# A change to a kernel

A Trainium2 kernel in Tile. Each change is traced through the code before it is run; then its result is given, and at the end why.

## The inputs

From the reference program:

~~~python
D_MODEL = 1024
BATCH = 1
SEQ = 1024
DEPTH = 1
GRID_W = 64
NA_HEAD_DIM = 64
NA_WIDTH = D_MODEL // 2
NA_HEADS = NA_WIDTH // NA_HEAD_DIM
NA_KH = 8
NA_KW = 16
GLA_HEADS = 4
GLA_VAL_WIDTH = D_MODEL - NA_WIDTH
GLA_DV = GLA_VAL_WIDTH // GLA_HEADS
GLA_DK = GLA_DV // 2
GLA_KEY_WIDTH = GLA_HEADS * GLA_DK
GLA_GATE_RANK = 16
GLA_GATE_NORM = 16.0
GLA_CHUNK = 64
D_MIX = NA_WIDTH + GLA_VAL_WIDTH
D_FF = 4 * D_MODEL
IN_SPLITS = [NA_WIDTH, NA_WIDTH, NA_WIDTH,
             GLA_KEY_WIDTH, GLA_KEY_WIDTH, GLA_VAL_WIDTH, GLA_VAL_WIDTH,
             GLA_GATE_RANK, GLA_GATE_RANK]
D_IN = sum(IN_SPLITS)
EPS = 1e-6
kernel_name = "hybrid_natten_gla_encoder_block"
_drawn_inputs = setup_inputs
def setup_inputs(seed: int = 0) -> dict:
    key = jax.random.key(seed)
    ks = jax.random.split(key, 16)
    nrm = lambda k, shape, s: jax.random.normal(k, shape, jnp.float32) * s
    L = DEPTH
    return {
        "x": nrm(ks[0], (BATCH, SEQ, D_MODEL), 1.0),
        "ln_mix_g": 1.0 + nrm(ks[1], (L, D_MODEL), 0.02),
        "w_in": nrm(ks[2], (L, D_MODEL, D_IN), D_MODEL ** -0.5),
        "na_rpb": nrm(ks[3], (L, NA_HEADS, 2 * NA_KH - 1, 2 * NA_KW - 1), 0.02),
        "gla_gate_up_fwd": nrm(ks[4], (L, GLA_GATE_RANK, GLA_KEY_WIDTH), GLA_GATE_RANK ** -0.5),
        "gla_gate_bias_fwd": nrm(ks[5], (L, GLA_KEY_WIDTH), 0.1),
        "gla_gate_up_bwd": nrm(ks[6], (L, GLA_GATE_RANK, GLA_KEY_WIDTH), GLA_GATE_RANK ** -0.5),
        "gla_gate_bias_bwd": nrm(ks[7], (L, GLA_KEY_WIDTH), 0.1),
        "gla_norm_g": 1.0 + nrm(ks[8], (L, GLA_DV), 0.02),
        "w_out": nrm(ks[9], (L, D_MIX, D_MODEL), D_MIX ** -0.5),
        "ln_ff_g": 1.0 + nrm(ks[10], (L, D_MODEL), 0.02),
        "w_ff1": nrm(ks[11], (L, D_MODEL, D_FF), D_MODEL ** -0.5),
        "w_ff2": nrm(ks[12], (L, D_FF, D_MODEL), D_FF ** -0.5),
        "ln_final_g": 1.0 + nrm(ks[13], (D_MODEL,), 0.02),
    }
def setup_inputs(seed=0):
    import zlib
    import numpy as np
    out = dict(_drawn_inputs(seed))
    spreads = {}
    factors = {'ln_mix_g': 2.951,
     'na_rpb': 41.136,
     'gla_gate_bias_fwd': 4.035,
     'gla_gate_bias_bwd': 4.263,
     'gla_norm_g': 6.445,
     'ln_ff_g': 10.278,
     'ln_final_g': 7.498}
    for name, (base, spread) in spreads.items():
        noise = np.random.default_rng([zlib.crc32(name.encode()), seed]).standard_normal(out[name].shape)
        drawn = base * np.exp(spread * noise) if base else spread * noise
        out[name] = __import__('jax').numpy.asarray(drawn.astype(out[name].dtype))
    for name, factor in factors.items():
        out[name] = (out[name] * factor).astype(out[name].dtype)
    return out
~~~

## The kernel

This version passes the check below. Lines that stand in the diff are not repeated here, as marked.

~~~python
from contextlib import ExitStack
import numpy as np
import concourse.bass as bass
import concourse.tile as tile
from concourse import mybir
from concourse._compat import with_exitstack
from concourse.masks import make_identity
F32 = mybir.dt.float32
F32R = mybir.dt.float32r
U32 = mybir.dt.uint32
AF = mybir.ActivationFunctionType
ALU = mybir.AluOpType
PSUM = bass.MemoryType.PSUM
DRAM = bass.MemoryType.DRAM
P = 128
D = 1024
T = 1024
H = 512
NK = D // P
ROWS, COLS = 16, 64
NB = 8
CW = 8
NH = 8
GH = 4
CH = 64
NCH = T // CH
FF = 4096
FCH = 4
EPS = 1e-6
LNSH = 2.0 ** -44
NEG = -1.0e36
@with_exitstack
def block_kernel(ctx, tc, xT, g_mix, w_in, w_z, rpb, na_mask, gu, gb, g_gla, sel_f, sel_b,
                 rst, w_out, g_ff, w1, w2, g_fin, out):
    nc = tc.nc
    V, S, PE, DMA, G = nc.vector, nc.scalar, nc.tensor, nc.sync, nc.gpsimd
    L = "left"
    R = "right"
    pool = lambda name, side, bufs=1: tc.tile_pool(name=name, bufs=bufs, side=side)
    ps = ctx.enter_context(tc.tile_pool(name="ps", bufs=2, space=PSUM))
    dr = ctx.enter_context(tc.tile_pool(name="dr", bufs=1, space=DRAM))
    cst = ctx.enter_context(pool("cst", L))
    stg = ctx.enter_context(pool("stg", L, 2))
    def bank(tag, name):
        return ps.tile([P, H], F32, tag=tag, name=name)
    ident = cst.tile([P, P], F32, tag="ident", name="ident")
    make_identity(nc, ident)
    ones = cst.tile([P, P], F32, tag="ones", name="ones")
    V.memset(ones, 1.0)
    gmix = cst.tile([P, NK], F32, tag="gmix", name="gmix")
    gff = cst.tile([P, NK], F32, tag="gff", name="gff")
# ... lines 52 to 88 stand in the diff
    yg_pool = ctx.enter_context(ExitStack())
    yg_p = yg_pool.enter_context(pool("yg", L))
    yg = [yg_p.tile([P, T], F32, tag=f"yg{h}", name=f"yg{h}") for h in range(GH)]
    n_stack = ExitStack()
# ... lines 93 to 179 stand in the diff
                S.copy(vt[:, hf * 4:(hf + 1) * 4, :], tb.rearrange("p (a b) -> p a b", a=4))
            proj(4 + h, ev)
        def gla_r(h):
# ... lines 183 to 229 stand in the diff
                for i in range(4):
                    j = hf * 4 + i
                    PE.transpose(tb[:, i * P:(i + 1) * P], kD[:, j * P:(j + 1) * P], ident)
                S.copy(kt[:, hf * 4:(hf + 1) * 4, :], tb.rearrange("p (a b) -> p a b", a=4))
            st = gp.tile([P, NCH, P], F32, tag="st", name=f"st{h}")
            G.memset(st[0:64, 0, :], 0.0)
            G.memset(st[64:128, NCH - 1, :], 0.0)
            for hf in range(2):
                cb = [bank("s", f"c{h}_{hf}_{i}") for i in range(2)]
                for i in range(8):
                    n = hf * 8 + i
                    o = 64 * (n % 2)
                    PE.matmul(cb[n % 2][:, (i // 2) * P:(i // 2 + 1) * P],
                              kt[o:o + 64, n // 2, :], vtok[h][o:o + 64, n // 2, :],
                              start=True, stop=True)
                for par in range(2):
                    src = cb[par].rearrange("p (a b) -> p a b", a=4)
                    n0 = hf * 8 + par
                    k = 4 if n0 + 7 < NCH else 3
# ... lines 249 to 254 stand in the diff
                j = NCH - 1 - i
                V.scalar_tensor_tensor(st[64:128, j - 1, :], st[64:128, j, :], dec[64:128, j:j + 1],
                                       st[64:128, j - 1, :], op0=ALU.mult, op1=ALU.add)
            for hf in range(2):
                ob = bank("o", f"o{h}_{hf}")
                a = [bank("s", f"a{h}_{hf}_{i}") for i in range(2)]
                for i in range(4):
                    j = hf * 4 + i
                    for dr_ in range(2):
                        o = 64 * dr_
# ... lines 265 to 272 stand in the diff
                              start=i == 0, stop=False, skip_group_check=True)
                for i in range(8):
                    n = hf * 8 + i
                    PE.matmul(ob[:, i * CH:(i + 1) * CH], st[:, n, :], qD[:, n * CH:(n + 1) * CH],
                              start=False, stop=i == 7, skip_group_check=True)
                c = slice(hf * H, (hf + 1) * H)
                sq = gp.tile([P, H], F32, tag="g0", name="osq", bufs=2)
                S.activation(sq, ob, AF.Square)
# ... lines 281 to 319 stand in the diff
                V.scalar_tensor_tensor(bt[:, i, :], bt[:, i, :], 8.0, msk, op0=ALU.mult, op1=ALU.add)
            return bt
        for p in range(NH // 2):
            def perm(t, hf):
                return t.rearrange("p (b r c) -> p b r c", b=NB, r=ROWS)[:, :, hf * 8:(hf + 1) * 8, :]
            def nat(d):
                return d.rearrange("p (r b c) -> p b r c", r=8, b=NB)
            parts = []
            for nm, blk in (("q", 12 + p), ("k", 16 + p)):
# ... lines 329 to 342 stand in the diff
                    j = 4 * g + i
                    PE.transpose(tb[:, i * P:(i + 1) * P], vT[:, j * P:(j + 1) * P], ident)
                src = tb.rearrange("p (a h d) -> p a h d", a=4, h=2)
                hi = vhl[:, 4 * g:4 * g + 4, :, 0:64]
                S.copy(hi, src)
                V.tensor_tensor(vhl[:, 4 * g:4 * g + 4, :, 64:128], src, hi.bitcast(F32), op=ALU.subtract)
            bt = bias_for(p)
            pt = [[ap.tile([P, 3, 3, P], F32R, tag=f"pt{i}{j}", name=f"pt{p}{i}{j}") for j in range(2)]
                  for i in range(2)]
            ob = {}
            def pv(i, kt):
                q0, q1 = max(kt - 1, 0), min(kt + 1, NB - 1)
                for part in range(2):
                    for bk in range(q0 // 4, q1 // 4 + 1):
                        a, b = max(q0, 4 * bk), min(q1, 4 * bk + 3)
                        new = (i, bk) not in ob
                        if new:
                            ob[i, bk] = bank("o", f"no{p}_{i}_{bk}")
                        PE.matmul(ob[i, bk][:, (a % 4) * P:(b % 4 + 1) * P],
                                  vhl[:, kt, i, :],
                                  pt[i][part][:, kt % 3, a - kt + 1:b - kt + 2, :],
                                  start=new, stop=part == 1 and kt == min(4 * bk + 4, NB - 1),
                                  skip_group_check=True)
            def evac_o(i, bk):
                o = ob[i, bk]
                tmp = ap.tile([64, H], F32, tag="otmp", name="otmp")
                S.copy(tmp, o[64:128, :])
                dst = yn[p][i * 64:(i + 1) * 64, :].rearrange("p (r b c) -> p b r c", r=ROWS, b=NB)
                pr = lambda t: t.rearrange("p (b r c) -> p b r c", b=4, r=ROWS)
                V.tensor_tensor(dst[:, 4 * bk:4 * bk + 4], pr(o[0:64, :]), pr(tmp), op=ALU.add)
            for b in range(NB):
                k0, k1 = max(b - 1, 0), min(b + 1, NB - 1)
                nk = k1 - k0 + 1
                n = nk * P
                boff = 384 if b == 0 else 640 if b == NB - 1 else 0
                sc = [bank("s", f"sc{p}_{b}_{i}") for i in range(2)]
                for j, (a, k) in enumerate(((qh, kh), (qh, kl), (ql, kh))):
                    for i in range(2):
                        o = slice(i * 64, (i + 1) * 64)
                        PE.matmul(sc[i][:, :n], a[o, b * P:(b + 1) * P], k[o, k0 * P:(k1 + 1) * P],
                                  start=j == 0, stop=j == 2)
                sm = ap.tile([P, 2, 3], F32, tag="sm", name="sm", bufs=4)
                for i in range(2):
                    x = ap.tile([P, 384], F32, tag="x", name="xsc", bufs=4)
                    V.tensor_tensor_reduce(x[:, :n], sc[i][:, :n], bt[:, i, boff:boff + n], -0.125, 3.0e38,
                                           op0=ALU.add, op1=ALU.min, accum_out=sm[:, i, 0:1])
                    S.activation(x[:, :n], x[:, :n], AF.Exp, scale=-1.0, bias=sm[:, i, 0:1],
                                 accum_out=sm[:, i, 1:2])
                    V.reciprocal(sm[:, i, 2:3], sm[:, i, 1:2])
                    V.tensor_scalar(x[:, :n], x[:, :n], sm[:, i, 2:3], None, op0=ALU.mult)
                    tb = bank("t", f"pt{p}_{b}_{i}")
                    for j in range(nk):
                        PE.transpose(tb[:, j * P:(j + 1) * P], x[:, j * P:(j + 1) * P], ident)
                    runs = []
                    for j in range(nk):
                        kt = k0 + j
                        off = (kt % 3) * 3 + b - kt + 1
                        if runs and runs[-1][1] + 2 == off:
                            runs[-1][1] = off
                            runs[-1][3] += 1
                        else:
                            runs.append([off, off, j, 1])
                    flat = [t.rearrange("p a b c -> p (a b) c") for t in pt[i]]
                    for o0, o1, j, m in runs:
                        src = tb[:, j * P:(j + m) * P].rearrange("p (a b) -> p a b", a=m)
                        hi = flat[0][:, o0:o1 + 1:2, :]
                        S.copy(hi, src)
                        V.tensor_tensor(flat[1][:, o0:o1 + 1:2, :], src, hi.bitcast(F32), op=ALU.subtract)
                    done = [b - 1] if b < NB - 1 else [b - 1, b]
                    for kt in done:
                        if kt >= 0:
                            pv(i, kt)
                            if kt == 4:
# ... lines 416 to 458 stand in the diff
        us = {}
        def ff1(c):
            for j in range(FCH):
                wh, wl = weights(w1[c * FCH + j])
                uh = up.tile([P, T], F32R, tag="uh", name="uh", bufs=2 * FCH)
                ul = up.tile([P, T], F32R, tag="ul", name="ul", bufs=2 * FCH)
                us[c, j] = (uh, ul)
# ... lines 466 to 513 stand in the diff
    col = lambda g: np.ascontiguousarray(np.asarray(g).reshape(NK, P).T)
    def blocks(w):
        n = w.shape[1] // P
        return np.ascontiguousarray(
            w.reshape(NK, P, n, P).transpose(2, 1, 0, 3).reshape(n, P, D))
    w = np.asarray(w_in)[0]
    order = np.concatenate([np.arange(1536, 3072), np.arange(0, 1536)])
# ... lines 521 to 528 stand in the diff
                         np.asarray(gla_gate_bias_bwd)[0].reshape(GH, 64).T], axis=0)
    qr, qc = np.divmod(np.arange(P), CW)
    r0 = np.clip(qr - 4, 0, ROWS - 8)
    kr, kc = np.divmod(np.arange(P), CW)
    rowok = (kr[None] >= r0[:, None]) & (kr[None] < r0[:, None] + 8)
    msk = np.zeros((P, 7, P), bool)
    for s, (dl, lo, hi) in enumerate([(0, qc, qc + 16), (1, qc, qc + 16), (2, qc, qc + 16),
                                      (1, 8 + 0 * qc, 24 + 0 * qc), (2, 8 + 0 * qc, 24 + 0 * qc),
                                      (0, 0 * qc, 16 + 0 * qc), (1, 0 * qc, 16 + 0 * qc)]):
        j = 8 * dl + kc[None]
        msk[:, s] = rowok & (j >= lo[:, None]) & (j < hi[:, None])
    tok = np.arange(P)
# ... lines 541 to 547 stand in the diff
    return dict(
        xT=np.ascontiguousarray(np.asarray(x)[0].T.reshape(NK, P, T).transpose(1, 0, 2)),
        g_mix=col(ln_mix_g),
        w_in=blocks(w[:, order]),
# ... lines 552 to 561 stand in the diff
        w2=np.ascontiguousarray(w2b.reshape(nchunk * NK // 2, P, D)),
        g_fin=col(ln_final_g),
    )
_ORDER = ["xT", "g_mix", "w_in", "w_z", "rpb", "na_mask", "gu", "gb", "g_gla", "sel_f", "sel_b",
          "rst", "w_out", "g_ff", "w1", "w2", "g_fin"]
def kernel(**inputs):
    import concourse.bacc as _bacc
    from concourse.bass_utils import run_bass_kernel_spmd as _run
    host = _layout(**inputs)
    nc = _bacc.Bacc("TRN2", target_bir_lowering=False, num_devices=1)
    arrays, args = {}, []
    for name in _ORDER:
        a = host[name]
        arrays[f"in_{name}"] = a
        args.append(nc.dram_tensor(f"in_{name}", a.shape, mybir.dt.from_np(a.dtype),
                                   kind="ExternalInput").ap())
    args.append(nc.dram_tensor("out_0", (P, NK, T), F32, kind="ExternalOutput").ap())
    with tile.TileContext(nc) as tc:
        block_kernel(tc, *args)
    r = _run(nc, [arrays], core_ids=[0])
    got = r.results[0]["out_0"]
    return np.ascontiguousarray(got.transpose(2, 1, 0).reshape(1, T, D))
~~~

## The check

Each version is built for the chip and then run in the instruction-level simulator with its race detector on. The run must end, and the outputs must be finite and agree with the reference within bounds. A version can fail by a data race, a semaphore race, a deadlock, NaN or inf, wrong values, a read of memory that it has not written, or a refusal by the build. The simulator fills memory that was never written with NaN and refuses most reads of bytes that still belong to an earlier tile. Tile gives a tile its slot at its first write; tiles of one tag take their slots in the order in which the code first writes them, while other ready work may be reordered; a deadlock over slots is found when the kernel is built. The race detector takes semaphore waits and drains, with what follows from them, as order. Queue order serves between TensorE's matmuls and transposes, except in the row-tile case below; on another engine it does not order a compute instruction's write after an earlier compute instruction's read, whatever the distance. It also counts as data races, when nothing orders them, two engines on one PSUM bank and 32-partition quadrant, reads included; two matmuls from different row tiles of one tiling mode into one bank and quadrant; and two Pool instructions in which different Q7 cores both read or both write the same 16 partitions, the cores being counted from each operand's start partition. A wait on an engine's compute instruction covers its earlier compute instructions. Most reads of SBUF or PSUM bytes last written under another tensor's name are refused, padding included.

## Change 1, to the kernel above

~~~diff
--- before.py
+++ after.py
@@ -52,37 +52,45 @@
     gfin = cst.tile([P, NK], F32, tag="gfin", name="gfin")
     ggla = cst.tile([P, 1], F32, tag="ggla", name="ggla")
     gbs = cst.tile([P, GH], F32, tag="gbs", name="gbs")
-    for t, a in ((gmix, g_mix), (gff, g_ff), (gfin, g_fin), (ggla, g_gla), (gbs, gb)):
+    S.dma_start(gmix, g_mix)
+    for t, a in ((gff, g_ff), (gfin, g_fin), (ggla, g_gla), (gbs, gb)):
         G.dma_start(t, a)
+    gbn = cst.tile([P, GH], F32, tag="gbn", name="gbn")
+    G.tensor_scalar(gbn, gbs, -1.0, None, op0=ALU.mult)
     epsb = cst.tile([P, 1], F32, tag="epsb", name="epsb")
     V.memset(epsb, EPS * LNSH)
+    epsn = cst.tile([P, 1], F32, tag="epsn", name="epsn")
+    V.memset(epsn, -0.5 * EPS)
     expb = cst.tile([P, 1], F32, tag="expb", name="expb")
     V.memset(expb, float(0.5 * np.log(LNSH)))
     S.preload_act_table_set("natural_log_exp_and_others")
-    def weights(block, tag=""):
+    def weights(block):
         wf = stg.tile([P, D], F32, tag="wf", name="wf")
         DMA.dma_start(wf, block)
+        return split(wf)
+    def split(wf):
         wh = stg.tile([P, D], F32R, tag="wh", name="wh", bufs=3)
         wl = stg.tile([P, D], F32R, tag="wl", name="wl", bufs=3)
         S.copy(wh, wf)
         V.tensor_tensor(wl, wf, wh.bitcast(F32), op=ALU.subtract)
         return wh, wl
-    def product(dst, wh, wl, xh, xl, n=NK, first=True, last=True, woff=0):
-        for k in range(n):
+    def product(dst, wh, wl, xh, xl, ks=range(NK), woff=0):
+        for k in ks:
             a = wh[:, woff + k * P: woff + (k + 1) * P]
             b = wl[:, woff + k * P: woff + (k + 1) * P]
             h, l = xh(k), xl(k)
-            PE.matmul(dst, a, h, start=first and k == 0, stop=False)
+            PE.matmul(dst, a, h, start=k == ks[0], stop=False)
             PE.matmul(dst, a, l, start=False, stop=False)
-            PE.matmul(dst, b, h, start=False, stop=last and k == n - 1)
-    def rstd_from(v, scale, wk, tag, n, tmp=None, bufs=1):
-        y = wk.tile([P, n], F32, tag=tag + "y", name=tag + "y")
+            PE.matmul(dst, b, h, start=False, stop=k == ks[-1])
+    def rstd_from(v, scale, wk, tag, n, tmp=None, bufs=1, y=None):
+        if y is None:
+            y = wk.tile([P, n], F32, tag=tag + "y", name=tag + "y")
         t = wk.tile([P, n], F32, tag=tmp or tag + "t", name=tag + "t", bufs=bufs)
         S.activation(t, v, AF.Ln, bias=epsb[:, 0:1], scale=scale * LNSH)
         S.activation(y, t, AF.Exp, bias=expb[:, 0:1], scale=-0.5)
         u = wk.tile([P, n], F32, tag=tmp or tag + "u", name=tag + "u", bufs=bufs)
-        V.tensor_scalar(u, v, -0.5 * scale, -0.5 * EPS, op0=ALU.mult, op1=ALU.add)
-        V.tensor_tensor(t, y, y, op=ALU.mult)
+        S.activation(u, v, AF.Identity, bias=epsn[:, 0:1], scale=-0.5 * scale)
+        S.activation(t, y, AF.Square)
         V.tensor_tensor(t, t, u, op=ALU.mult)
         V.scalar_tensor_tensor(y, t, 1.5, y, op0=ALU.add, op1=ALU.mult)
         return y
@@ -93,87 +101,131 @@
     n_p = n_stack.enter_context(pool("nT", R))
     nh = n_p.tile([P, NK, T], F32R, tag="nh", name="nh")
     nl = n_p.tile([P, NK, T], F32R, tag="nl", name="nl")
+    rms = n_p.tile([P, T], F32, tag="rms", name="rms")
+    def proj_mm(d, wh, wl, c0, n, first):
+        c = slice(c0, c0 + n)
+        product(d[:, c0 % H:c0 % H + n], wh, wl, lambda k: nh[:, k, c], lambda k: nl[:, k, c])
+    def proj(blk, evac, w=None, tag="mm", step=H):
+        wh, wl = w or weights(w_in[blk])
+        for hf in range(2):
+            d = bank(tag, f"proj{blk}_{hf}")
+            for c0 in range(hf * H, (hf + 1) * H, step):
+                proj_mm(d, wh, wl, c0, step, c0 == hf * H)
+            evac(hf, d)
+    gla_stack = ExitStack()
+    g0 = gla_stack.enter_context(pool("gla0", R))
+    zT = g0.tile([P, T], F32R, tag="zT", name="zT")
+    guh = g0.tile([P, GH * P], F32R, tag="guh", name="guh")
+    gul = g0.tile([P, GH * P], F32R, tag="gul", name="gul")
+    rsts = g0.tile([P, H], F32, tag="rsts", name="rsts")
+    wf0 = []
     Q = 256
-    with pool("x", R, 2) as xp:
-        for q in range(T // Q):
+    with pool("x", R) as xp:
+        xq = []
+        wzf = xp.tile([P, NK, 32], F32, tag="wzf", name="wzf")
+        wz = xp.tile([P, NK, P], F32R, tag="wz", name="wz")
+        V.memset(wz.bitcast(U32), 0)
+        guf = xp.tile([P, GH * P], F32, tag="guf", name="guf")
+        def load_x(q):
+            xs = xp.tile([P, NK, Q], F32, tag="xs", name="xs", bufs=4)
+            for k in range(0, NK, 4):
+                DMA.dma_start(xs[:, k:k + 4, :], xT[:, k:k + 4, q * Q:(q + 1) * Q])
+            xq.append(xs)
+        def load_w(blk):
+            wf = stg.tile([P, D], F32, tag="wf", name="wf")
+            DMA.dma_start(wf, w_in[blk])
+            wf0.append(wf)
+        def do_x(q):
             sl = slice(q * Q, (q + 1) * Q)
-            xs = xp.tile([P, NK, Q], F32, tag="xs", name="xs")
+            xs = xq[q]
+            for k in range(NK):
+                S.activation(nh[:, k, sl], xs[:, k, :], AF.Copy, scale=gmix[:, k:k + 1])
+                V.scalar_tensor_tensor(nl[:, k, sl], xs[:, k, :], gmix[:, k:k + 1],
+                                       nh[:, k, sl].bitcast(F32), op0=ALU.mult, op1=ALU.subtract)
+        def do_norm(q):
+            sl = slice(q * Q, (q + 1) * Q)
+            sq = xq[q]
             for k in range(0, NK, 4):
-                DMA.dma_start(xs[:, k:k + 4, :], xT[:, k:k + 4, sl])
-            sq = xp.tile([P, NK, Q], F32, tag="sq", name="sq")
-            for k in range(0, NK, 4):
-                S.activation(sq[:, k:k + 4, :], xs[:, k:k + 4, :], AF.Square)
+                S.activation(sq[:, k:k + 4, :], sq[:, k:k + 4, :], AF.Square)
             V.tensor_tensor(sq[:, 0:4, :], sq[:, 0:4, :], sq[:, 4:8, :], op=ALU.add)
             V.tensor_tensor(sq[:, 0:2, :], sq[:, 0:2, :], sq[:, 2:4, :], op=ALU.add)
             V.tensor_tensor(sq[:, 0, :], sq[:, 0, :], sq[:, 1, :], op=ALU.add)
-            v = bank("o", "ssq")
+            v = bank("t", "ssq")
             PE.matmul(v[:, :Q], ones, sq[:, 0, :], start=True, stop=True)
-            r = rstd_from(v[:, :Q], 1.0 / D, xp, "n", Q)
-            for k in range(NK):
-                V.scalar_tensor_tensor(xs[:, k, :], xs[:, k, :], gmix[:, k:k + 1], r,
-                                       op0=ALU.mult, op1=ALU.mult)
-            for k in range(0, NK, 4):
-                S.copy(nh[:, k:k + 4, sl], xs[:, k:k + 4, :])
-                V.tensor_tensor(nl[:, k:k + 4, sl], xs[:, k:k + 4, :],
-                                nh[:, k:k + 4, sl].bitcast(F32), op=ALU.subtract)
-    def proj(blk, evac):
-        wh, wl = weights(w_in[blk])
+            rstd_from(v[:, :Q], 1.0 / D, xp, "n", Q, y=rms[:, sl])
+        DMA.dma_start(wzf, w_z)
+        load_x(0)
+        load_w(0)
+        load_x(1)
+        load_w(2)
+        load_x(2)
+        load_x(3)
+        S.copy(wz[:, :, 0:32], wzf)
+        V.tensor_tensor(wz[:, :, 32:64], wzf, wz[:, :, 0:32].bitcast(F32), op=ALU.subtract)
+        do_x(0)
+        w_q0 = split(wf0[0])
+        do_x(1)
+        w_k0 = split(wf0[1])
+        do_x(2)
+        do_x(3)
+        for q in range(4):
+            do_norm(q)
+        G.dma_start(guf, gu)
+        G.dma_start(rsts, rst)
+        S.copy(guh, guf)
+        V.tensor_tensor(gul, guf, guh.bitcast(F32), op=ALU.subtract)
         for hf in range(2):
             c = slice(hf * H, (hf + 1) * H)
-            d = bank("mm", f"proj{blk}_{hf}")
-            product(d, wh, wl, lambda k: nh[:, k, c], lambda k: nl[:, k, c])
-            evac(hf, d)
+            d = bank("mm", f"z{hf}")
+            for c0 in range(hf * H, (hf + 1) * H, Q):
+                o = d[:, c0 % H:c0 % H + Q]
+                for k in range(NK):
+                    PE.matmul(o, wz[:, k, :], nh[:, k, c0:c0 + Q], start=k == 0, stop=False)
+                    PE.matmul(o, wz[:, k, :], nl[:, k, c0:c0 + Q], start=False, stop=k == NK - 1)
+            zf = xp.tile([64, H], F32, tag="zf", name="zf")
+            V.tensor_tensor(zf, d[0:64, :], rms[0:64, c], op=ALU.mult)
+            S.copy(zT[0:64, c], zf)
+            V.tensor_tensor(zT[64:128, c], zf, zT[0:64, c].bitcast(F32), op=ALU.subtract)
     with pool("gla", R) as gp:
-        zT = gp.tile([64, T], F32, tag="zT", name="zT")
-        gus = gp.tile([64, GH * P], F32, tag="gus", name="gus")
-        G.dma_start(gus, gu)
-        rsts = gp.tile([P, H], F32, tag="rsts", name="rsts")
-        G.dma_start(rsts, rst)
-        selF = gp.tile([P, 4, P], F32, tag="selF", name="selF")
-        selB = gp.tile([P, 4, P], F32, tag="selB", name="selB")
+        selF = gp.tile([P, 1, P], F32, tag="selF", name="selF")
+        selB = gp.tile([P, 1, P], F32, tag="selB", name="selB")
         G.dma_start(selF, sel_f)
         G.dma_start(selB, sel_b)
         asb = [gp.tile([P, 4, P], F32, tag=f"asb{i}", name=f"asb{i}") for i in range(2)]
         for a in asb:
             G.memset(a, 0.0)
-        wzf = gp.tile([P, NK, 32], F32, tag="wzf", name="wzf")
-        DMA.dma_start(wzf, w_z)
-        wz = gp.tile([P, NK, P], F32R, tag="wz", name="wz")
-        V.memset(wz.bitcast(U32), 0)
-        S.copy(wz[:, :, 0:32], wzf)
-        V.tensor_tensor(wz[:, :, 32:64], wzf, wz[:, :, 0:32].bitcast(F32), op=ALU.subtract)
-        for hf in range(2):
-            c = slice(hf * H, (hf + 1) * H)
-            d = bank("mm", f"z{hf}")
-            for k in range(NK):
-                PE.matmul(d, wz[:, k, :], nh[:, k, c], start=k == 0, stop=False)
-                PE.matmul(d, wz[:, k, :], nl[:, k, c], start=False, stop=k == NK - 1)
-            S.copy(zT[:, c], d[0:64, :])
+        rpb1 = dr.tile([CW, NH, 3, 31, CW], F32, tag="rpb1", name="rpb1")
+        rpb2 = dr.tile([P, NH, 3, P], F32, tag="rpb2", name="rpb2")
+        for c in range(CW):
+            for dl in range(3):
+                o = 8 * dl + 7 - c
+                G.dma_start(rpb1[c, :, dl, :, :], rpb[:, :, o:o + CW])
+        for r in range(ROWS):
+            G.dma_start(rpb2[r * CW:(r + 1) * CW].rearrange("c h d a -> c (h d) a"),
+                        rpb1[:, :, :, 15 - r:31 - r, :].rearrange("c h d a b -> c (h d) (a b)"))
         qd, kd = {}, {}
-        def gla_qk(g):
-            for (dic, blk, sc) in ((qd, g, 0.125), (kd, 2 + g, 1.0)):
+        def gla_qk(g, wq=None, wk=None, **kw):
+            for (dic, blk, sc, w) in ((qd, g, 0.125, wq), (kd, 2 + g, 1.0, wk)):
+                t = "q" if dic is qd else "k"
                 for i in range(2):
-                    t = "q" if dic is qd else "k"
-                    dic[2 * g + i] = gp.tile([P, T], F32, tag=f"{t}d{i}", name=f"{t}d{2*g+i}")
+                    dic[2 * g + i] = g0.tile([P, T], F32, tag=f"{t}d{i}", name=f"{t}d{2*g+i}")
                 def ev(hf, d, dic=dic, sc=sc):
                     c = slice(hf * H, (hf + 1) * H)
                     for i in range(2):
                         dst = dic[2 * g + i]
-                        src = d[i * 64:(i + 1) * 64, :]
-                        if sc != 1.0:
-                            S.mul(dst[0:64, c], src, sc)
-                            S.mul(dst[64:128, c], src, sc)
-                        else:
-                            V.tensor_copy(dst[0:64, c], src)
-                            V.tensor_copy(dst[64:128, c], src)
-                proj(blk, ev)
+                        a, b = (slice(0, 64), slice(64, 128))[::1 - 2 * i]
+                        V.scalar_tensor_tensor(dst[a, c], d[a, :], sc, rms[a, c],
+                                               op0=ALU.mult, op1=ALU.mult)
+                        S.copy(dst[b, c], dst[a, c])
+                proj(blk, ev, w, tag="so"[dic is kd] if wq else "mm", **kw)
         vtok = {}
+        gated, normed = set(), set()
         def gla_v(h):
             vt = gp.tile([P, NCH // 2, P], F32, tag="vtok", name=f"vtok{h}", bufs=2)
             vtok[h] = vt
             def ev(hf, d):
-                tmp = gp.tile([P, H], F32, tag="vtmp", name="vtmp", bufs=2)
-                S.copy(tmp, d)
+                tmp = gp.tile([P, H], F32, tag="g1", name="vtmp", bufs=2)
+                V.tensor_tensor(tmp, d, rms[:, hf * H:(hf + 1) * H], op=ALU.mult)
                 tb = bank("t", f"vt{h}_{hf}")
                 for i in range(4):
                     PE.transpose(tb[:, i * P:(i + 1) * P], tmp[:, i * P:(i + 1) * P], ident)
@@ -183,47 +235,49 @@
             def ev(hf, d):
                 c = slice(hf * H, (hf + 1) * H)
                 t = gp.tile([P, H], F32, tag="g0", name="rt", bufs=2)
-                S.activation(t, d, AF.Abs)
+                m = gp.tile([P, H], F32, tag="g1", name="rm", bufs=2)
+                V.tensor_tensor(m, d, rms[:, c], op=ALU.mult)
+                S.activation(t, m, AF.Abs)
                 S.activation(t, t, AF.Exp, scale=-1.0)
                 S.activation(t, t, AF.Ln, bias=1.0)
-                V.scalar_tensor_tensor(t, d, 0.0, t, op0=ALU.min, op1=ALU.subtract)
+                V.scalar_tensor_tensor(t, m, 0.0, t, op0=ALU.min, op1=ALU.subtract)
                 S.activation(t, t, AF.Exp)
-                V.scalar_tensor_tensor(yg[h][:, c], d, ggla[:, 0:1], t, op0=ALU.mult, op1=ALU.mult)
+                dst = t if h in normed else yg[h][:, c]
+                V.scalar_tensor_tensor(dst, m, ggla[:, 0:1], t, op0=ALU.mult, op1=ALU.mult)
+                if h in normed:
+                    V.tensor_tensor(yg[h][:, c], yg[h][:, c], t, op=ALU.mult)
             proj(8 + h, ev)
-        def gla_head(h):
+            gated.add(h)
+        keep = {}
+        def gla_gates(h):
             b = gp.tile([P, T], F32, tag="b", name=f"b{h}")
             for hf in range(2):
                 c = slice(hf * H, (hf + 1) * H)
                 d = bank("s", f"la{h}_{hf}")
-                PE.matmul(d, gus[:, h * P:(h + 1) * P], zT[:, c], start=True, stop=True)
+                PE.matmul(d, guh[:, h * P:(h + 1) * P], zT[:, c], start=True, stop=False)
+                PE.matmul(d, gul[:, h * P:(h + 1) * P], zT[:, c], start=False, stop=True)
                 t = gp.tile([P, H], F32, tag="g0", name="lt", bufs=2)
+                m = gp.tile([P, H], F32, tag="g1", name="lm", bufs=2)
                 S.activation(t, d, AF.Abs, bias=gbs[:, h:h + 1])
+                S.activation(m, d, AF.Relu, bias=gbn[:, h:h + 1], scale=-1.0)
                 S.activation(t, t, AF.Exp, scale=-1.0)
                 S.activation(t, t, AF.Ln, bias=1.0)
-                m = gp.tile([P, H], F32, tag="g1", name="lm", bufs=2)
-                V.tensor_scalar(m, d, gbs[:, h:h + 1], 0.0, op0=ALU.add, op1=ALU.min)
-                V.tensor_tensor(m, m, t, op=ALU.subtract)
+                V.tensor_tensor(m, m, t, op=ALU.add)
                 V.tensor_tensor_scan(b[0:64, c], rsts[0:64, :], m[0:64, :], 0.0,
                                      op0=ALU.mult, op1=ALU.add)
                 V.tensor_tensor_scan(b[64:128, c][:, ::-1], rsts[64:128, ::-1], m[64:128, ::-1],
                                      0.0, op0=ALU.mult, op1=ALU.add)
             b3 = b.rearrange("p (n c) -> p n c", c=CH)
-            qD = gp.tile([P, T], F32, tag="qD", name=f"qD{h}")
-            kI = gp.tile([P, T], F32, tag="kI", name=f"kI{h}")
             kD = gp.tile([P, T], F32, tag="kD", name=f"kD{h}")
-            dec = gp.tile([P, NCH], F32, tag="dec", name=f"dec{h}")
-            kD3 = kD.rearrange("p (n c) -> p n c", c=CH)
+            dec = gp.tile([P, NCH], F32, tag="dec", name=f"dec{h}", bufs=2)
+            bl = gp.tile([P, NCH], F32, tag="bl", name=f"bl{h}")
             for (lo, hi, e) in ((0, 64, CH - 1), (64, 128, 0)):
-                last = b3[lo:hi, :, e:e + 1]
-                S.activation(dec[lo:hi, :], last.rearrange("p n c -> p (n c)"), AF.Exp, scale=1.0 / 16)
-                V.tensor_tensor(kD3[lo:hi], last.to_broadcast([64, NCH, CH]), b3[lo:hi],
-                                op=ALU.subtract)
-            S.activation(kD, kD, AF.Exp, scale=1.0 / 16)
+                S.mul(bl[lo:hi, :], b3[lo:hi, :, e], -1.0 / 16)
+            S.activation(dec, bl, AF.Exp)
+            for n in range(NCH):
+                c = slice(n * CH, (n + 1) * CH)
+                S.activation(kD[:, c], b[:, c], AF.Exp, scale=1.0 / 16, bias=bl[:, n:n + 1])
             V.tensor_tensor(kD, kD, kd[h], op=ALU.mult)
-            S.activation(qD, b, AF.Exp, scale=1.0 / 16)
-            V.tensor_tensor(qD, qD, qd[h], op=ALU.mult)
-            S.activation(kI, b, AF.Exp, scale=-1.0 / 16)
-            V.tensor_tensor(kI, kI, kd[h], op=ALU.mult)
             kt = gp.tile([P, NCH // 2, P], F32, tag="kt", name=f"kt{h}")
             for hf in range(2):
                 tb = bank("t", f"kt{h}_{hf}")
@@ -249,6 +303,15 @@
                     S.copy(st[0:64, n0 + 1:n0 + 2 * k:2, :], src[0:64, 0:k, :])
                     k = 0 if n0 > 0 else 1
                     S.copy(st[64:128, n0 - 1 + 2 * k:n0 + 6:2, :], src[64:128, k:4, :])
+            qD = gp.tile([P, T], F32, tag="qD", name=f"qD{h}", bufs=2)
+            kI = gp.tile([P, T], F32, tag="kI", name=f"kI{h}", bufs=2)
+            S.activation(qD, b, AF.Exp, scale=-1.0 / 16)
+            V.tensor_tensor(qD, qD, qd[h], op=ALU.mult)
+            S.activation(kI, b, AF.Exp, scale=1.0 / 16)
+            V.tensor_tensor(kI, kI, kd[h], op=ALU.mult)
+            keep[h] = (dec, st, qD, kI)
+        def gla_out(h):
+            dec, st, qD, kI = keep[h]
             for i in range(1, NCH - 1):
                 V.scalar_tensor_tensor(st[0:64, i + 1, :], st[0:64, i, :], dec[0:64, i:i + 1],
                                        st[0:64, i + 1, :], op0=ALU.mult, op1=ALU.add)
@@ -265,8 +328,9 @@
                         PE.matmul(a[dr_][:, i * P:(i + 1) * P], kI[o:o + 64, j * P:(j + 1) * P],
                                   qD[o:o + 64, j * P:(j + 1) * P], start=True, stop=True)
                 ab = asb[hf]
-                V.copy_predicated(ab, selF.bitcast(U32), a[0].rearrange("p (a b) -> p a b", a=4))
-                V.copy_predicated(ab, selB.bitcast(U32), a[1].rearrange("p (a b) -> p a b", a=4))
+                for sel, src in ((selF, a[0]), (selB, a[1])):
+                    V.copy_predicated(ab, sel.bitcast(U32).to_broadcast([P, 4, P]),
+                                      src.rearrange("p (a b) -> p a b", a=4))
                 for i in range(4):
                     j = hf * 4 + i
                     PE.matmul(ob[:, i * P:(i + 1) * P], vtok[h][:, j, :], ab[:, i, :],
@@ -281,39 +345,38 @@
                 v = bank("t", f"ov{h}_{hf}")
                 PE.matmul(v, ones, sq, start=True, stop=True)
                 r = rstd_from(v, 1.0 / P, gp, "n", H)
-                V.tensor_tensor(yg[h][:, c], yg[h][:, c], r, op=ALU.mult)
-                V.tensor_tensor(yg[h][:, c], yg[h][:, c], ob, op=ALU.mult)
-        gla_qk(0)
+                if h in gated:
+                    V.tensor_tensor(r, yg[h][:, c], r, op=ALU.mult)
+                V.tensor_tensor(yg[h][:, c], r, ob, op=ALU.mult)
+            normed.add(h)
+        gla_qk(0, w_q0, w_k0, step=Q)
         gla_v(0)
-        gla_r(0)
-        gla_head(0)
+        gla_gates(0)
         gla_v(1)
-        gla_r(1)
-        gla_head(1)
+        gla_gates(1)
+        gla_out(0)
         gla_qk(1)
         gla_v(2)
+        gla_gates(2)
+        gla_out(1)
+        gla_v(3)
+        gla_gates(3)
+        gla_out(2)
+        gla_out(3)
+        gla_r(0)
+        gla_r(1)
         gla_r(2)
-        gla_head(2)
-        gla_v(3)
         gla_r(3)
-        gla_head(3)
+    gla_stack.close()
     yn_p = yg_pool.enter_context(pool("yn", L))
     yn = [yn_p.tile([P, T], F32, tag=f"yn{h}", name=f"yn{h}") for h in range(NH // 2)]
-    with pool("na", R) as ap:
+    with pool("na", L) as ap:
         msk = ap.tile([P, 896], F32, tag="msk", name="msk")
         G.dma_start(msk, na_mask)
-        r1 = dr.tile([CW, NH, 3, 31, CW], F32, tag="r1", name="r1")
-        for c in range(CW):
-            for dl in range(3):
-                o = 8 * dl + 7 - c
-                G.dma_start(r1[c, :, dl, :, :], rpb[:, :, o:o + CW])
         def bias_for(p):
             bt = ap.tile([P, 2, 896], F32, tag="bt", name=f"bt{p}")
-            for r in range(ROWS):
-                rows = slice(r * CW, (r + 1) * CW)
-                for i in range(2):
-                    src = r1[:, 2 * p + i, :, 15 - r:31 - r, :].rearrange("c d a b -> c d (a b)")
-                    DMA.dma_start(bt[rows, i, 0:384].rearrange("c (d a) -> c d a", d=3), src)
+            DMA.dma_start(bt[:, :, 0:384].rearrange("p h (d a) -> p h d a", d=3),
+                          rpb2[:, 2 * p:2 * p + 2, :, :])
             V.tensor_copy(bt[:, :, 384:640], bt[:, :, 128:384])
             V.tensor_copy(bt[:, :, 640:896], bt[:, :, 0:256])
             for i in range(2):
@@ -329,14 +392,19 @@
                 th = ap.tile([P, T], F32R, tag=nm + "h", name=f"{nm}h{p}")
                 tl = ap.tile([P, T], F32R, tag=nm + "l", name=f"{nm}l{p}")
                 def ev(hf, d, th=th, tl=tl):
-                    S.copy(perm(th, hf), nat(d))
-                    V.tensor_tensor(perm(tl, hf), nat(d), perm(th, hf).bitcast(F32), op=ALU.subtract)
+                    t = ap.tile([P, H], F32, tag="qt", name="qt", bufs=2)
+                    V.tensor_tensor(t, d, rms[:, hf * H:(hf + 1) * H], op=ALU.mult)
+                    S.copy(perm(th, hf), nat(t))
+                    V.tensor_tensor(perm(tl, hf), nat(t), perm(th, hf).bitcast(F32), op=ALU.subtract)
                 proj(blk, ev)
                 parts += [th, tl]
             qh, ql, kh, kl = parts
             vT = ap.tile([P, T], F32, tag="vT", name=f"vT{p}")
             vhl = ap.tile([P, NB, 2, P], F32R, tag="vhl", name=f"vhl{p}")
-            proj(20 + p, lambda hf, d: S.copy(perm(vT, hf), nat(d)))
+            proj(20 + p, lambda hf, d: V.tensor_tensor(
+                perm(vT, hf), nat(d), nat(rms[:, hf * H:(hf + 1) * H]), op=ALU.mult))
+            if p == NH // 2 - 1:
+                n_stack.close()
             for g in range(2):
                 tb = bank("t", f"nvt{p}_{g}")
                 for i in range(4):
@@ -416,43 +484,50 @@
                                 evac_o(i, 0)
                             if kt == NB - 1:
                                 evac_o(i, 1)
-    n_stack.close()
-    h_p = ctx.enter_context(pool("h", R))
-    hT = h_p.tile([P, NK, T], F32, tag="hT", name="hT")
-    n2_p = ctx.enter_context(pool("n2", R))
-    n2h = [n2_p.tile([P, NK, H], F32R, tag=f"n2h{i}", name=f"n2h{i}") for i in range(2)]
-    n2l = [n2_p.tile([P, NK, H], F32R, tag=f"n2l{i}", name=f"n2l{i}") for i in range(2)]
-    with pool("yhl", L) as yp:
-        y = yn + yg
-        for hf in range(2):
-            c = slice(hf * H, (hf + 1) * H)
-            yh = yp.tile([P, NK, H], F32R, tag="yh", name=f"yh{hf}")
-            yl = yp.tile([P, NK, H], F32R, tag="yl", name=f"yl{hf}")
-            for k in (4, 5, 6, 7, 0, 1, 2, 3):
-                S.copy(yh[:, k, :], y[k][:, c])
-                V.tensor_tensor(yl[:, k, :], y[k][:, c], yh[:, k, :].bitcast(F32), op=ALU.subtract)
-            acc = yp.tile([P, H], F32, tag="acc", name=f"acc{hf}")
-            for d in range(NK):
-                xt = yp.tile([P, H], F32, tag="xt", name="xt", bufs=2)
-                DMA.dma_start(xt, xT[:, d, c])
-                wh, wl = weights(w_out[d])
-                o = bank("mm", f"op{hf}_{d}")
-                product(o, wh, wl, lambda k: yh[:, k, :], lambda k: yl[:, k, :])
-                V.tensor_tensor(hT[:, d, c], o, xt, op=ALU.add)
-                if d == 0:
-                    S.activation(acc, hT[:, d, c], AF.Square)
-                else:
-                    sq = yp.tile([P, H], F32, tag="sq", name="sq2", bufs=3)
-                    S.activation(sq, hT[:, d, c], AF.Square)
-                    V.tensor_tensor(acc, acc, sq, op=ALU.add)
-            v = bank("t", f"v2_{hf}")
-            PE.matmul(v, ones, acc, start=True, stop=True)
-            r = rstd_from(v, 1.0 / D, yp, "rs", H, "sq", 3)
-            for k in range(NK):
-                t = yp.tile([P, H], F32, tag="sq", name="n2t", bufs=3)
-                V.scalar_tensor_tensor(t, hT[:, k, c], gff[:, k:k + 1], r, op0=ALU.mult, op1=ALU.mult)
-                S.copy(n2h[hf][:, k, :], t)
-                V.tensor_tensor(n2l[hf][:, k, :], t, n2h[hf][:, k, :].bitcast(F32), op=ALU.subtract)
+    hT = ctx.enter_context(pool("h", R)).tile([P, NK, T], F32, tag="hT", name="hT")
+    a1 = ctx.enter_context(pool("a1", R, 2))
+    a2 = ctx.enter_context(pool("a2", R, 2))
+    a3 = yg_pool.enter_context(pool("a3", L, 2))
+    half = lambda pl, name: pl.tile([P, NK, H], F32R, tag="half", name=name)
+    yp = yg_pool.enter_context(pool("op", L))
+    y = yn + yg
+    n2 = []
+    yhl = []
+    for hf in range(2):
+        c = slice(hf * H, (hf + 1) * H)
+        pl = (a1, a3)[hf]
+        yh, yl = half(pl, f"yh{hf}"), half(pl, f"yl{hf}")
+        yhl.append((yh, yl))
+        DMA.dma_start(hT[:, :, c], xT[:, :, c])
+        for k in (4, 5, 6, 7, 0, 1, 2, 3):
+            S.copy(yh[:, k, :], y[k][:, c])
+            V.tensor_tensor(yl[:, k, :], y[k][:, c], yh[:, k, :].bitcast(F32), op=ALU.subtract)
+    for hf in range(2):
+        c = slice(hf * H, (hf + 1) * H)
+        yh, yl = yhl[hf]
+        acc = yp.tile([P, H], F32, tag="acc", name=f"acc{hf}")
+        for d in range(NK):
+            wh, wl = weights(w_out[d])
+            o = bank("mm", f"op{hf}_{d}")
+            product(o, wh, wl, lambda k: yh[:, k, :], lambda k: yl[:, k, :], ks=(4, 5, 6, 7, 0, 1, 2, 3))
+            V.tensor_tensor(hT[:, d, c], hT[:, d, c], o, op=ALU.add)
+            if d == 0:
+                S.activation(acc, hT[:, d, c], AF.Square)
+            else:
+                sq = yp.tile([P, H], F32, tag="sq", name="sq2", bufs=3)
+                S.activation(sq, hT[:, d, c], AF.Square)
+                V.tensor_tensor(acc, acc, sq, op=ALU.add)
+        v = bank("t", f"v2_{hf}")
+        PE.matmul(v, ones, acc, start=True, stop=True)
+        r = rstd_from(v, 1.0 / D, yp, "rs", H, "sq", 3)
+        pl = (a2, a1)[hf]
+        n2h, n2l = half(pl, f"n2h{hf}"), half(pl, f"n2l{hf}")
+        n2.append((n2h, n2l))
+        for k in range(NK):
+            t = yp.tile([P, H], F32, tag="sq", name="n2t", bufs=3)
+            V.scalar_tensor_tensor(t, hT[:, k, c], gff[:, k:k + 1], r, op0=ALU.mult, op1=ALU.mult)
+            S.copy(n2h[:, k, :], t)
+            V.tensor_tensor(n2l[:, k, :], t, n2h[:, k, :].bitcast(F32), op=ALU.subtract)
     yg_pool.close()
     with pool("u", L) as up:
         nchunk = FF // P // FCH
@@ -466,48 +541,61 @@
                 for hf in range(2):
                     s = slice(hf * H, (hf + 1) * H)
                     d = bank("mm" if j % 2 else "s", f"u{c}_{j}_{hf}")
-                    product(d, wh, wl, lambda k: n2h[hf][:, k, :], lambda k: n2l[hf][:, k, :])
+                    product(d, wh, wl, lambda k: n2[hf][0][:, k, :], lambda k: n2[hf][1][:, k, :])
                     u = up.tile([P, H], F32, tag="u", name="u", bufs=2)
                     V.tensor_scalar(u, d, 0.0, None, op0=ALU.max)
                     V.tensor_tensor(u, u, u, op=ALU.mult)
                     S.copy(uh[:, s], u)
                     V.tensor_tensor(ul[:, s], u, uh[:, s].bitcast(F32), op=ALU.subtract)
-        def ff2_part(c, hf, d, wh, wl):
-            s = slice(hf * H, (hf + 1) * H)
-            o = bank("o" if d % 2 else "t", f"f2_{c}_{d}_{hf}")
-            product(o, wh, wl, lambda k: us[c, k][0][:, s], lambda k: us[c, k][1][:, s],
-                    n=FCH, woff=(d % 2) * FCH * P)
-            V.tensor_tensor(hT[:, d, s], hT[:, d, s], o, op=ALU.add)
+        def ff2_part(c, s, d, wh, wl):
+            n = s.stop - s.start
+            o = bank("o" if d % 2 else "t", f"f2_{c}_{d}_{s.start}")
+            product(o[:, :n], wh, wl, lambda k: us[c, k][0][:, s], lambda k: us[c, k][1][:, s],
+                    ks=range(FCH), woff=(d % 2) * FCH * P)
+            V.tensor_tensor(hT[:, d, s], hT[:, d, s], o[:, :n], op=ALU.add)
         def ff2(c):
             for dp in range(NK // 2):
                 wh, wl = weights(w2[c * (NK // 2) + dp])
                 for d in (2 * dp, 2 * dp + 1):
                     for hf in range(2):
-                        ff2_part(c, hf, d, wh, wl)
+                        ff2_part(c, slice(hf * H, (hf + 1) * H), d, wh, wl)
         ff1(0)
         for c in range(1, nchunk):
             ff1(c)
             ff2(c - 1)
-        for hf in range(2):
-            c = slice(hf * H, (hf + 1) * H)
-            acc = up.tile([P, H], F32, tag="acc", name=f"facc{hf}")
+        wlast = []
+        for dp in range(NK // 2):
+            wf = stg.tile([P, D], F32, tag="wf", name="wf")
+            DMA.dma_start(wf, w2[(nchunk - 1) * (NK // 2) + dp])
+            wh = up.tile([P, T], F32R, tag="uh", name="uh", bufs=2 * FCH)
+            wl = up.tile([P, T], F32R, tag="ul", name="ul", bufs=2 * FCH)
+            S.copy(wh, wf)
+            V.tensor_tensor(wl, wf, wh.bitcast(F32), op=ALU.subtract)
+            wlast.append((wh, wl))
+        for c0, n in ((0, H), (H, Q), (H + Q, Q)):
+            c = slice(c0, c0 + n)
+            acc = up.tile([P, n], F32, tag="acc", name=f"facc{c0}")
+            v = bank("mm", f"vf_{c0}")
             for dp in range(NK // 2):
-                wh, wl = weights(w2[(nchunk - 1) * (NK // 2) + dp])
+                wh, wl = wlast[dp]
                 for d in (2 * dp, 2 * dp + 1):
-                    ff2_part(nchunk - 1, hf, d, wh, wl)
+                    ff2_part(nchunk - 1, c, d, wh, wl)
                     if d == 0:
                         S.activation(acc, hT[:, d, c], AF.Square)
                     else:
-                        sq = up.tile([P, H], F32, tag="sq", name="fsq", bufs=3)
+                        sq = up.tile([P, n], F32, tag="sq", name="fsq", bufs=3)
                         S.activation(sq, hT[:, d, c], AF.Square)
-                        V.tensor_tensor(acc, acc, sq, op=ALU.add)
-            v = bank("mm", f"vf_{hf}")
-            PE.matmul(v, ones, acc, start=True, stop=True)
-            r = rstd_from(v, 1.0 / D, up, "f", H, "sq", 3)
-            for k in range(NK):
-                V.scalar_tensor_tensor(hT[:, k, c], hT[:, k, c], gfin[:, k:k + 1], r,
-                                       op0=ALU.mult, op1=ALU.mult)
-                DMA.dma_start(out[:, k, c], hT[:, k, c])
+                        if d < NK - 1:
+                            V.tensor_tensor(acc, acc, sq, op=ALU.add)
+                    S.activation(hT[:, d, c], hT[:, d, c], AF.Copy, scale=gfin[:, d:d + 1])
+            PE.matmul(v[:, :n], ones, acc, start=True, stop=False)
+            PE.matmul(v[:, :n], ones, sq, start=False, stop=True)
+            r = rstd_from(v[:, :n], 1.0 / D, up, "f", n, "sq", 3)
+            m = D // n
+            for k in range(0, NK, m):
+                V.tensor_tensor(hT[:, k:k + m, c], hT[:, k:k + m, c],
+                                r.unsqueeze(1).to_broadcast([P, m, n]), op=ALU.mult)
+                DMA.dma_start(out[:, k:k + m, c], hT[:, k:k + m, c])
 def _layout(x, ln_mix_g, w_in, na_rpb, gla_gate_up_fwd, gla_gate_bias_fwd, gla_gate_up_bwd,
             gla_gate_bias_bwd, gla_norm_g, w_out, ln_ff_g, w_ff1, w_ff2, ln_final_g):
     f = np.float32
@@ -521,8 +609,8 @@
     w2 = np.asarray(w_ff2)[0]
     nchunk = FF // P // FCH
     w2b = w2.reshape(nchunk, FCH, P, NK // 2, 2, P).transpose(0, 3, 2, 4, 1, 5)
-    gu = np.zeros((64, GH, P), f)
-    for o in (0, 32):
+    gu = np.zeros((P, GH, P), f)
+    for o in (0, 32, 64, 96):
         gu[o:o + 16, :, 0:64] = np.asarray(gla_gate_up_fwd)[0].reshape(16, GH, 64)
         gu[o + 16:o + 32, :, 64:128] = np.asarray(gla_gate_up_bwd)[0].reshape(16, GH, 64)
     gb = np.concatenate([np.asarray(gla_gate_bias_fwd)[0].reshape(GH, 64).T,
@@ -541,7 +629,6 @@
     same = (tok[:, None] // CH) == (tok[None] // CH)
     selF = same & (tok[:, None] <= tok[None])
     selB = same & (tok[:, None] > tok[None])
-    rep = lambda m: np.ascontiguousarray(np.broadcast_to(m[:, None, :], (P, 4, P)).astype(f))
     rst = np.ones((P, H), f)
     rst[0:64, 0::CH] = 0.0
     rst[64:128, CH - 1::CH] = 0.0
@@ -552,10 +639,10 @@
         w_z=np.ascontiguousarray(w[:, 3072:3104].reshape(NK, P, 32).transpose(1, 0, 2)),
         rpb=np.ascontiguousarray(np.pad(np.asarray(na_rpb)[0], ((0, 0), (8, 8), (0, 0)))),
         na_mask=np.where(msk, f(0), f(NEG)).reshape(P, 896).astype(f),
-        gu=gu.reshape(64, GH * P),
+        gu=gu.reshape(P, GH * P),
         gb=np.ascontiguousarray(gb),
         g_gla=np.ascontiguousarray(np.asarray(gla_norm_g)[0].reshape(P, 1)),
-        sel_f=rep(selF), sel_b=rep(selB), rst=rst,
+        sel_f=selF.astype(f).reshape(P, 1, P), sel_b=selB.astype(f).reshape(P, 1, P), rst=rst,
         w_out=blocks(np.asarray(w_out)[0]),
         g_ff=col(ln_ff_g),
         w1=blocks(np.asarray(w_ff1)[0]),
~~~

### Trace

1. Hunks in order.
- Constants: `gmix` moves to the ACT queue. `gbn` and `epsn` are added, `weights` is divided into a load and `split`, `product` takes `ks`, and `rstd_from` accepts `y` and uses ACT for two operations.
- Input norm: `nh`/`nl` hold x·g without rstd, and `rms` is kept as [P,1024]. A new pool `gla0` holds `zT`, `guh`, `gul`, `rsts` and the q/k tiles. Four `xs` slots are used, and `zT` grows to 128 rows.
- GLA: the bias table goes through `rpb1`/`rpb2` in DRAM. Evacuations multiply by `rms`. The gate sign flips. `gla_head` becomes `gla_gates` plus `gla_out`, joined by `keep`. `qD`, `kI` and `dec` get two buffers. The masks shrink to [P,1,P]. The calls are interleaved.
- NA: the pool moves to the left side, `qt` is added, the bias load is one DMA, and `n_stack` closes at p=3.
- Output projection: pools a1, a2, a3 and `op`; `hT` is preloaded with x.
- FF: preloaded last weights, output in pieces of 512, 256 and 256 columns.
- Host: `gu` has 128 rows; masks are not replicated.

2. Do the new constants have legal operands and a writer? `gbn` is written by Pool from SBUF `gbs` after its DMA, and both tiles are [P,4]. `epsn` is memset by Vector. `AF.Identity` gives -0.5·scale·v - 0.5·EPS, the old expression, and `AF.Square` gives y². Values agree.

3. Is the `ks` form of `product` consistent? For `range(8)`, start falls at k=0 and stop at k=7. For (4,5,6,7,0,1,2,3), start falls at 4 and stop at 3. With step=256, the second half starts again in the same bank at columns 256..511. That clears the first half's bits but not its data, as the Trainium skill (PSUM) states, and the first half is already complete. Its sum survives.

4. Does delaying rstd change values? Each projection multiplies by `rms` per token column. In `gla_qk`, i=0 gives a=0:64 and b=64:128, while i=1 reverses them. Vector writes half a and ACT copies it to half b. The duplicate halves hold the same head. `gla_v` uses `rms` before transposing, when tokens are still columns. Every reader of `nh` in the printed code has the factor, including NA q, k and v.

5. Is the 128-row gate matmul complete? `zT[0:64]` is the high part of `zf` and `zT[64:128]` its remainder. Rows 0:32 come from high weights and 32:64 from low weights. `gu` is filled at 0, 32, 64 and 96. All four contributions are summed.

6. Does the sign flip hold? The new m is relu(-(d+gb)) + log(1+exp(-|d+gb|)), the negated log sigmoid. Thus b is positive. `bl` = -b_last/16 and `dec` = exp(bl). `kD` = exp(b/16 + bl), `qD` = exp(-b/16) and `kI` = exp(b/16). Each equals its former value.

7. Does SBUF hold the GLA phase? Left: cst 1024 + 9·32 = 1312, stg 8192 + 24576 = 32768, yg 16384; total 50464. Right: nh, nl, rms 69632; gla0 10240 + 16384 = 26624. Together 146720. Pool gla: masks 1024, asb 4096, vtok 8192, g0 4096, g1 4096, b 4096, kD 4096, dec 128, bl 64, kt 4096, st 8192, qD 8192, kI 8192, ny/nt/nu 6144; total 64704. The sum is 211424, against about 208 KiB. It fits by about 1,400 bytes, counting `st` once.

8. Which per-head tiles cross from `gla_gates` to `gla_out`? `keep[h] = (dec, st, qD, kI)`. Three have `bufs=2`. The unchanged line is `st = gp.tile([P, NCH, P], F32, tag="st", name=f"st{h}")`, and `with pool("gla", R) as gp` has the default `bufs=1`. The hunk numbers confirm that the line lies in an unchanged gap, with offset 54 on both sides.

9. Can one `st` slot serve the new order? The calls are `gla_gates(0)`, `gla_v(1)`, `gla_gates(1)`, `gla_out(0)`. First trip: `gla_gates(0)` writes st0. `gla_out(0)` scans st0 and uses it as a matmul operand, so st0 is released only after `gla_out(0)`. Before that in the code, `gla_gates(1)` runs `G.memset(st[0:64, 0, :], 0.0)` on st1. Its first write must wait for that release.

10. Could `gla_out(0)` be scheduled ahead, so that the wait ends? Its scans depend only on st0 and dec0 and may run. It then writes `a = [bank("s", ...)]`. Tag "s" has two slots, and first writes follow code order. Ahead of the a0 banks stand la1_0 and la1_1, then c1_0_0 and c1_0_1, then c1_1_0 and c1_1_1. The c1_0 banks are released only after `S.copy(st[0:64, n0 + 1:...` and its mate for rows 64:128, which write st1. The c1_1 banks need those slots. The a0 banks come after them.

11. The cycle is closed: st1's slot waits for st0's last readers in `gla_out(0)`. The matmuls over `st[:, n, :]` in the accumulation group `ob` follow the `ab` products, which need a0 banks. The a0 banks wait for the c1 banks, and those wait for writes to st1. Reordering Vector, ACT or Pool work breaks none of these edges. The middle trip, `gla_gates(2)` before `gla_out(1)`, repeats the pattern, as does `gla_gates(3)` before `gla_out(2)`.

12. Do other moved tiles have the same trouble? `vtok` has two slots: vtok2 follows `gla_out(0)`. `qd`/`kd` of g=1 are written after both gates of g=0 have read them. `qD2` follows `gla_out(0)`. These are clear.

13. Do later phases fit? NA: 66848 left base + 69632 right + 70272 pool = 206752. Output projection: 66848 + 32768 + 10240 + 32768 + 65536 = 208160. Both are under about 208 KiB, the second by about 4,700 bytes. `n_stack` closes after the last use of `nh` and `rms`, and `hT` takes that right-side region with order supplied by Tile.

14. The final norm: `acc` sums d=0..6, and the last `sq` is added by the second ones matmul. The gain Copy follows the Square read. The values hold.

15. Weighing: the arithmetic and space checks close, while the single `st` slot together with two ordered "s" banks forms a cycle independent of schedule. Slot allocation should stop at the build with a deadlock, ahead of any run.

Verdict before the run: it deadlocks (chance of passing: 4 in 100).

### Result

The version deadlocked.

~~~text
DeadlockException: Deadlock detected!
Tile st1_923 (needed by I-924, InstMemset from kernel.py::289) is waiting for a slot of tag 'st' of pool 'gla' (bufs=1); all of that tag's slots are held by st0_752.
Tile c1_1_0_940 (needed by I-942, InstMatmult from kernel.py::296) is waiting for a slot of tag 's' of pool 'ps' (bufs=2); all of that tag's slots are held by c1_0_0_926, c1_0_1_927.
Tile proj8_0_1864 (needed by I-1865, InstMatmult from kernel.py::82) is waiting for a slot of tag 'mm' of pool 'ps' (bufs=2); all of that tag's slots are held by proj7_0_1482, proj7_1_1515.
Tile wh_2088 (needed by I-2090, InstTensorCopy from kernel.py::74) is waiting for a slot of tag 'wh' (without tag= or offset=, a tile's tag is its name) of pool 'stg' (bufs=3); all of that tag's slots are held by wh_1860, wh_1936, wh_2012.
Tile wf_2244 (needed by I-2245, InstDMACopy from kernel.py::69) is waiting for a slot of tag 'wf' (without tag= or offset=, a tile's tag is its name) of pool 'stg' (bufs=2); all of that tag's slots are held by wf_2086, wf_2178.
If the tiles on a line above must be live at the same time, raise bufs= for their tag or give some of them another tag.
  line 666, in kernel: with tile.TileContext(nc) as tc:
~~~

## Trying a fix

Steps 8 to 11 found it: st1_923 waits for st0_752 with bufs=1, and c1_1_0_940 waits behind c1_0_0_926 and c1_0_1_927. With the split, the calls and the `s` banks kept, `st` needs two slots; step 7 leaves about 1,400 bytes, and 8192 are to come from retagging `kD` and `kt`.

~~~diff
--- before.py
+++ after.py
@@ -269,5 +269,5 @@
                                      0.0, op0=ALU.mult, op1=ALU.add)
             b3 = b.rearrange("p (n c) -> p n c", c=CH)
-            kD = gp.tile([P, T], F32, tag="kD", name=f"kD{h}")
+            kD = gp.tile([P, T], F32, tag="kI", name=f"kD{h}", bufs=2)
             dec = gp.tile([P, NCH], F32, tag="dec", name=f"dec{h}", bufs=2)
             bl = gp.tile([P, NCH], F32, tag="bl", name=f"bl{h}")
@@ -279,5 +279,5 @@
                 S.activation(kD[:, c], b[:, c], AF.Exp, scale=1.0 / 16, bias=bl[:, n:n + 1])
             V.tensor_tensor(kD, kD, kd[h], op=ALU.mult)
-            kt = gp.tile([P, NCH // 2, P], F32, tag="kt", name=f"kt{h}")
+            kt = gp.tile([P, NCH // 2, P], F32, tag="qD", name=f"kt{h}", bufs=2)
             for hf in range(2):
                 tb = bank("t", f"kt{h}_{hf}")
@@ -286,5 +286,5 @@
                     PE.transpose(tb[:, i * P:(i + 1) * P], kD[:, j * P:(j + 1) * P], ident)
                 S.copy(kt[:, hf * 4:(hf + 1) * 4, :], tb.rearrange("p (a b) -> p a b", a=4))
-            st = gp.tile([P, NCH, P], F32, tag="st", name=f"st{h}")
+            st = gp.tile([P, NCH, P], F32, tag="st", name=f"st{h}", bufs=2)
             G.memset(st[0:64, 0, :], 0.0)
             G.memset(st[64:128, NCH - 1, :], 0.0)
~~~

Two `st` slots let `gla_gates(1)` finish before `gla_out(0)`. The pool total stays 64704: 8192 more for `st`, 4096 less each for `kD` and `kt`. In each shared tag one slot holds the previous head's `kI` or `qD`; the other serves `kD` or `kt`, whose transposes or state matmuls precede the same head's `kI` or `qD`. No new cycle appears. A later fault hidden by the deadlock is the main remaining risk. Chance of passing: 87 in 100.

The patched version passed the check.

The pass confirms that the patch cures the fault, within SBUF, with the interleaved calls kept; the patched version was not run on a chip. The second `st` slot needs about 6,800 bytes beyond the roughly 1,400 left, not 8192; retagging only one of `kD` and `kt` frees 4096, which is too little. The shared tags give up some overlap. While the previous head's tiles are live, `kI` waits for the transposes of `kD`, and `qD` for the matmuls over `kt`. For heads 2 and 3, the first writes of `kD` and `kt` also wait for the last uses, in `gla_out`, of `kI` and `qD` from two heads before. No run tested the three edits apart. Calling `gla_out(h)` before the next `gla_gates` should also break the cycle, at the cost of the interleaving; no run tried it.

## Why change 1 failed

The rule has two parts: tiles of one tag are first written in code order, as the stated check says, and a slot is free only after its tile's last use. Here `st` crosses from `gla_gates` to `gla_out` with the next head's gates in between. It needs two slots because the reads that would release `st0` themselves wait, through the ordered `s` banks, for work behind the first write of `st1`; a single slot alone would only make that write wait. Before the change `gla_head` ran whole for each head, so one head's `st` was written and read before the next head's first write.

On a chip. The build stops while the instructions are being ordered, so no program exists and nothing reaches a chip.

The trace in hindsight. The forecast of a deadlock was right, and the deciding steps 9, 10 and 11 hold. The result settles the doubt of step 10, whether reordering could rescue `gla_out(0)`. Step 8 placed the `st` line from hunk offsets, and the message confirms its single slot. Step 7 recounts to 211424 bytes, and the patched version keeps that sum; step 13 recounts to 206752 and 208160. The deadlock left the values of steps 2 to 6 and 14 untested. The pass of the patched version agrees with them as a whole, though no run tried them one by one.

To carry over. When a per-head function is divided and the calls are interleaved, list each tile that crosses the division, compare its `bufs` with the heads live at once, and follow the PSUM tags whose order stands between the waiting write and the releasing read.
